# A change to a kernel

A Trainium2 kernel in Tile. Each change is traced through the code before it is run; then its result is given, and at the end why.

## The inputs

From the reference program:

~~~python
D_MODEL = 2048
BATCH = 1
SEQ = 256
DEPTH = 1
MIX_WIDTH = D_MODEL
DIFF_WIDTH = MIX_WIDTH // 2
MLA_WIDTH = MIX_WIDTH - DIFF_WIDTH
DIFF_HEAD_DIM = 64
DIFF_V_DIM = 2 * DIFF_HEAD_DIM
DIFF_HEADS = DIFF_WIDTH // DIFF_V_DIM
DIFF_ROT_DIM = DIFF_HEAD_DIM // 4
ROPE_THETA = 500000.0
LAMBDA_INIT_STD = 0.1
MLA_V_DIM = 128
MLA_HEADS = MLA_WIDTH // MLA_V_DIM
MLA_NOPE_DIM = 128
MLA_ROPE_DIM = 64
MLA_ROPE_THETA = 10000.0
Q_LORA_RANK = D_MODEL // 4
KV_LORA_RANK = D_MODEL // 8
D_FF = 4 * D_MODEL
Q_BLOCK = 128
NORM_EPS = 1e-6
N_MOD = 6
DIFF_Q_COLS = DIFF_HEADS * 2 * DIFF_HEAD_DIM
DIFF_K_COLS = DIFF_HEADS * 2 * DIFF_HEAD_DIM
DIFF_V_COLS = DIFF_HEADS * DIFF_V_DIM
IN_COLS = DIFF_Q_COLS + DIFF_K_COLS + DIFF_V_COLS + Q_LORA_RANK + KV_LORA_RANK + MLA_ROPE_DIM
HEAD_DIM = 64
A_Q_HEADS = 12
A_KV_HEADS = 4
A_GROUP = A_Q_HEADS // A_KV_HEADS
WINDOW = 128
BLOCK = 128
B_HEADS = 12
C_HEADS = 4
C_HEAD_DIM = 128
MEM_TOKENS = 256
N_BRANCHES = 3
EPS = 1e-6
def setup_inputs(seed=0):
    out = dict(first_inputs(seed))
    for name, value in second_inputs(seed + 1).items():
        if name != "x":
            out[name + "_2"] = value
    return out
def setup_inputs(seed=0):
    import zlib
    import numpy as np
    out = dict(_drawn_inputs(seed))
    spreads = {}
    factors = {'g_norm_mix': 8.0,
     'lambda_q1': 46.634,
     'lambda_k1': 64.0,
     'lambda_q2': 8.0,
     'lambda_k2': 8.0,
     'g_diff_sub': 7.286,
     'g_q_a': 8.0,
     'g_kv_a': 8.0,
     'g_norm_ffn': 3.498,
     'g_final': 2.795,
     'norm_gain_2': 7.348,
     'mem_norm_gain_2': 8.0,
     'q_gain_a_2': 8.0,
     'k_gain_a_2': 8.0,
     'sinks_a_2': 64.0,
     'q_gain_b_2': 8.0,
     'k_gain_b_2': 8.0,
     'q_gain_c_2': 8.0,
     'k_gain_c_2': 8.0}
    for name, (base, spread) in spreads.items():
        noise = np.random.default_rng([zlib.crc32(name.encode()), seed]).standard_normal(out[name].shape)
        drawn = base * np.exp(spread * noise) if base else spread * noise
        out[name] = __import__('jax').numpy.asarray(drawn.astype(out[name].dtype))
    for name, factor in factors.items():
        out[name] = (out[name] * factor).astype(out[name].dtype)
    return out
~~~

## The kernel

This version passes the check below.

~~~python
import math
from contextlib import ExitStack
import numpy as np
import concourse.bass as bass
import concourse.tile as tile
from concourse import mybir
from concourse._compat import with_exitstack
F32 = mybir.dt.float32
F32R = mybir.dt.float32r
I32 = mybir.dt.int32
AF = mybir.ActivationFunctionType
ALU = mybir.AluOpType
AX = mybir.AxisListType
P = 128
T = 256
D = 2048
KT = D // P
EPS = 1e-6
BIG = 1e30
LAMBDA_INIT = 0.8 - 0.6 * float(np.exp(-0.3 * 0))
MLA_H, DIFF_H = 8, 8
A_ORDER = [0, 3, 1, 4, 2, 5, 6, 9, 7, 10, 8, 11]
NG = 4
GK = KT // NG
W_IN_STRIPS = [(512, 2), (320, 2)] + [(512, 2)] * 6
W2_STRIPS = [(512, 2), (512, 2), (268, 2), (512, 2), (512, 2), (512, 2), (384, 2), (384, 2), (512, 2)]
SMALL = {}
_off = 0
for _n, _w in [
    ("c", 16), ("g_mix", 16), ("g_ffn", 16), ("g_final", 16), ("g_norm2", 16), ("g_mem", 16),
    ("b_ada", 96), ("g_q_a", 4), ("g_kv_a", 2), ("g_diff", 1), ("qga", 1), ("kga", 1), ("qgb", 1),
    ("kgb", 1), ("qgc", 1), ("kgc", 1), ("sinks", 12), ("b_forget", 12), ("lam", 256),
]:
    SMALL[_n] = (_off, _w)
    _off += _w
NSMALL = _off
CONST = {}
_off = 0
for _n, _w in [("ident", 128), ("tri", 128), ("rel", 384), ("mask", 384), ("inv", 40)]:
    CONST[_n] = (_off, _w)
    _off += _w
NCONST = _off
def slopes():
    return [float(np.float32(2.0) ** np.float32(-8.0 * h / 12.0)) for h in range(1, 13)]
@with_exitstack
def block_kernel(ctx: ExitStack, tc: tile.TileContext, I: dict, out: bass.AP):
    nc = tc.nc
    PSUM = bass.MemoryType.PSUM
    R = dict(inn=1.0, lat=1.0, att=1.0, out=1.0, out2=1.0, mk=1.0, ff1=0.5, ff2=0.5)
    B = dict(raw=5, mraw=3, gacc=1, hi=4, lo=4, u=47, tmp=5, mm=3, sc=2, tp=2, o=1)
    A = dict(mla=0.8, diff=0.6, a=0.5, c=0.5, b=0.5, fly=5, n1=64)
    cp = ctx.enter_context(tc.tile_pool(name="cp", bufs=1))
    ring = ctx.enter_context(tc.tile_pool(name="ring", bufs=1))
    up = ctx.enter_context(tc.tile_pool(name="up", bufs=1))
    tp = ctx.enter_context(tc.tile_pool(name="tp", bufs=1))
    pp = ctx.enter_context(tc.tile_pool(name="pp", bufs=1, space=PSUM))
    ctx.enter_context(tc.manual_schedule())
    uid = [0]
    def nm(s):
        uid[0] += 1
        return f"{s}_{uid[0]}"
    def U(shape=(P, 512), dt=F32, s="u"):
        return up.tile(list(shape), dt, tag="u", bufs=B["u"], name=nm(s))
    def small(w, s="s"):
        return tp.tile([P, w], F32, tag="small", bufs=16, name=nm(s), padded_shape=[P, 64])
    def tmp(shape=(P, 256), s="t"):
        return tp.tile(list(shape), F32, tag="tmp", bufs=B["tmp"], name=nm(s))
    def bank(tag):
        return pp.tile([P, 512], F32, tag=tag, bufs=B[tag], name=nm(tag))
    consts = cp.tile([P, NCONST], F32, name="consts")
    smalls = cp.tile([P, NSMALL], F32, name="smalls")
    nc.sync.dma_start(smalls, I["smalls"])
    def C(n):
        o, w = CONST[n]
        return consts[:, o:o + w]
    def S(n, i=None):
        o, w = SMALL[n]
        return smalls[:, o:o + w] if i is None else smalls[:, o + i:o + i + 1]
    ident = C("ident")
    ones = cp.tile([P, P], F32, name="ones")
    nc.gpsimd.memset(ones, 1.0)
    neghalf = cp.tile([P, 32], F32, name="neghalf")
    nc.gpsimd.memset(neghalf, -0.5)
    def act(out_, in_, func=AF.Copy, **kw):
        return nc.scalar.activation(out_, in_, func, **kw)
    def ts(out_, in_, s1, op0, s2=None, op1=None, eng=None, **kw):
        eng = eng or nc.vector
        if op1 is None:
            return eng.tensor_scalar(out_, in_, s1, None, op0, **kw)
        return eng.tensor_scalar(out_, in_, s1, s2, op0, op1, **kw)
    def tt(out_, a, b, op, eng=None):
        return (eng or nc.vector).tensor_tensor(out_, a, b, op)
    def stt(out_, a, s, b, op0, op1, eng=None):
        return (eng or nc.vector).scalar_tensor_tensor(out_, a, s, b, op0, op1)
    def f(ap):
        return ap.bitcast(F32)
    def split(act_t, v):
        act(act_t[:, 0:T], v)
        tt(act_t[:, T:2 * T], v, f(act_t[:, 0:T]), ALU.subtract)
    def mm(o, a, b, start, stop, **kw):
        return nc.tensor.matmul(o, a, b, start=start, stop=stop, **kw)
    def tr(o, i):
        return nc.tensor.transpose(o, i, ident)
    main = []
    plan = []
    at = dict(dma=0, rdy=0, take=0)
    raws, ready = {}, {}
    slot = [0]
    waiting = []
    heads, flying = [], []
    pace = dict(mod=1.0, head=0.0)
    credit = dict(mod=0.0, head=0.0)
    def prefetch():
        while at["rdy"] < min(len(plan), at["take"] + B["hi"]):
            while at["dma"] < min(len(plan), at["rdy"] + B["raw"]):
                src, w = plan[at["dma"]]
                raw = ring.tile([P, 1024], F32, tag="raw", bufs=B["raw"], name=nm("raw"))
                nc.sync.dma_start(raw[:, :w], src)
                raws[at["dma"]] = raw
                at["dma"] += 1
            w = plan[at["rdy"]][1]
            raw = raws.pop(at["rdy"])
            hi = ring.tile([P, 1024], F32R, tag="hi", bufs=B["hi"], name=nm("hi"))
            act(hi[:, :w], raw[:, :w])
            lo = ring.tile([P, 1024], F32R, tag="lo", bufs=B["lo"], name=nm("lo"))
            tt(lo[:, :w], raw[:, :w], f(hi[:, :w]), ALU.subtract)
            ready[at["rdy"]] = hi, lo
            at["rdy"] += 1
    def take():
        r = ready.pop(at["take"])
        at["take"] += 1
        return r
    def later(n, fn):
        waiting.append((slot[0] + n, fn))
    def end_slot():
        slot[0] += 1
        due = [w for w in waiting if w[0] <= slot[0]]
        for w in due:
            waiting.remove(w)
            w[1]()
        for g in list(flying):
            if next(g, None) is None:
                flying.remove(g)
        if heads and len(flying) < A["fly"]:
            credit["head"] = min(credit["head"] + pace["head"], 2.0)
            while heads and credit["head"] >= 1.0:
                credit["head"] -= 1.0
                g = heads.pop(0)
                if next(g, None) is not None:
                    flying.append(g)
        credit["mod"] += pace["mod"]
        while credit["mod"] >= 1.0:
            credit["mod"] -= 1.0
            mod_step()
    def idle(n):
        for _ in range(n):
            end_slot()
    def drain():
        while waiting or heads or flying:
            end_slot()
    def do(fn, *a):
        main.append((None, lambda: fn(*a)))
    def run():
        for chunks, g in main:
            if chunks:
                plan.extend(chunks)
        for chunks, g in main:
            if not chunks:
                g()
                continue
            it = g()
            for _ in chunks:
                prefetch()
                next(it)
                end_slot()
    def at_pace(**kw):
        do(lambda: pace.update(kw))
    def ws(srcs, acts, evac, comb=False, w=1024, rows=None):
        def body():
            ps = bank("mm")
            n = len(srcs) * (w // P)
            k = 0
            for c in range(len(srcs)):
                hi, lo = take()
                for j in range(w // P):
                    ws_mm(ps, hi[:, j * P:(j + 1) * P], lo[:, j * P:(j + 1) * P], acts[k], k == 0, k == n - 1, comb)
                    k += 1
                if c == len(srcs) - 1:
                    evac(ps)
                yield 1
        main.append(([(s, w) for s in srcs], body))
    def ws_mm(ps, wh, wl, a, start, stop, comb):
        if comb:
            mm(ps[:, 0:T], wh, a[:, 0:T], start, False)
            mm(ps[:, 0:T], wh, a[:, T:2 * T], False, False)
            mm(ps[:, 0:T], wl, a[:, 0:T], False, stop)
        else:
            mm(ps[:, 0:2 * T], wh, a, start, stop)
            mm(ps[:, 0:T], wl, a[:, 0:T], False, stop, skip_group_check=True)
    def xs(srcs, kpc, n, acts, evac):
        def body():
            ps = [bank("mm"), bank("mm")]
            last = len(srcs) * kpc - 1
            k = 0
            for c in range(len(srcs)):
                hi, lo = take()
                for j in range(kpc):
                    wh, wl = hi[:, j * n:(j + 1) * n], lo[:, j * n:(j + 1) * n]
                    a = acts[k]
                    for t in range(2):
                        ah, al = a[:, t * P:(t + 1) * P], a[:, T + t * P:T + (t + 1) * P]
                        mm(ps[t][:, :n], ah, wh, k == 0, False)
                        mm(ps[t][:, :n], ah, wl, False, False)
                        mm(ps[t][:, :n], al, wh, False, k == last)
                    k += 1
                if c == len(srcs) - 1:
                    evac(ps)
                yield 1
        main.append(([(s, kpc * n) for s in srcs], body))
    def halves(ps, out_):
        t = tmp(s="hv")
        act(t, ps[:, T:2 * T])
        tt(out_, ps[:, 0:T], t, ALU.add)
    def rsqrt(out_, ssq, n, w):
        ts(out_, ssq, 1.0 / n, ALU.mult, EPS, ALU.add, eng=nc.gpsimd)
        tt(out_, out_, neghalf[:, :w], ALU.pow, eng=nc.gpsimd)
    def sums(accs):
        ps = bank("tp")
        for t in range(2):
            for i, a in enumerate(accs):
                mm(ps[:, t:t + 1], a[:, t * P:(t + 1) * P], ones[:, 0:1], i == 0, i == len(accs) - 1)
        o = cp.tile([P, 2], F32, name=nm("cols"))
        nc.vector.tensor_copy(o, ps[:, 0:2])
        return o
    def rstd_cols(accs, n=D):
        o = sums(accs)
        rsqrt(o, o, n, 2)
        return o
    def bcast(cols):
        ps = bank("tp")
        for t in range(2):
            mm(ps[:, t * P:(t + 1) * P], cols[:, t:t + 1].to_broadcast([P, P]), ident, True, True)
        o = tp.tile([P, T], F32, tag="rstdb", bufs=2, name=nm("rstdb"))
        act(o, ps[:, :T])
        return o
    silu = cp.tile([P, 16], F32, name="silu")
    act(silu, S("c"), AF.Exp, scale=-1.0)
    ts(silu, silu, 1.0, ALU.add)
    nc.vector.reciprocal(silu, silu)
    tt(silu, silu, S("c"), ALU.mult)
    B0 = SMALL["b_ada"][0]
    mods, gates = {}, {}
    gsteps = []
    gat = dict(dma=0, step=0)
    graw = {}
    gacc = [None]
    def mod_pair(which, g, gain):
        def fin(acc):
            ps = bank("tp")
            for i in range(2 * GK):
                mm(ps[:, i:i + 1], acc[:, i * P:(i + 1) * P], ones[:, 0:1], True, True)
            o = cp.tile([P, 2 * GK], F32, name=nm("modc"))
            b = B0 + 48 * which + g * GK
            tt(o[:, :GK], ps[:, :GK], smalls[:, b:b + GK], ALU.add)
            tt(o[:, GK:], ps[:, GK:2 * GK], smalls[:, b + 16:b + 16 + GK], ALU.add)
            o1 = SMALL[gain][0] + g * GK
            stt(o[:, GK:], o[:, GK:], 1.0, smalls[:, o1:o1 + GK], ALU.add, ALU.mult)
            mods[which, g] = o
            if which == 0:
                hacts[g] = [mod_act(g * GK + j, o, j, rb[0]) for j in range(GK)]
        gsteps.extend((I["wada_p"][which, g, k], k, fin) for k in range(KT))
    def mod_gate(which):
        o = cp.tile([P, 16], F32, name=nm("gate"))
        b = B0 + 48 * which + 32
        for h in range(2):
            def fin(acc, h=h):
                ps = bank("tp")
                for i in range(8):
                    mm(ps[:, i:i + 1], acc[:, i * P:(i + 1) * P], ones[:, 0:1], True, True)
                tt(o[:, 8 * h:8 * h + 8], ps[:, :8], smalls[:, b + 8 * h:b + 8 * h + 8], ALU.add)
                if h:
                    gates[which] = o
            gsteps.extend((I["wada_g"][which, h, k], k, fin) for k in range(KT))
    def mod_load():
        while gat["dma"] < min(len(gsteps), gat["step"] + B["mraw"]):
            raw = ring.tile([P, 1024], F32, tag="mraw", bufs=B["mraw"], name=nm("mraw"))
            nc.sync.dma_start(raw, gsteps[gat["dma"]][0])
            graw[gat["dma"]] = raw
            gat["dma"] += 1
    def mod_step():
        i = gat["step"]
        if i >= len(gsteps):
            return
        mod_load()
        raw = graw.pop(i)
        _, k, fin = gsteps[i]
        gat["step"] += 1
        if k == 0:
            gacc[0] = ring.tile([P, 1024], F32, tag="gacc", bufs=B["gacc"], name=nm("gacc"))
            ts(gacc[0], raw, silu[:, 0:1], ALU.mult)
        else:
            stt(gacc[0], raw, silu[:, k:k + 1], gacc[0], ALU.mult, ALU.add)
        mod_load()
        if k == KT - 1:
            acc = gacc[0]
            later(1, lambda: fin(acc))
    def need(d, key):
        while key not in d:
            if not any(w for w in waiting):
                mod_step()
            for w in list(waiting):
                waiting.remove(w)
                w[1]()
        return d[key]
    for g in range(NG):
        mod_pair(0, g, "g_mix")
    mod_gate(0)
    for g in range(NG):
        mod_pair(1, g, "g_ffn")
    mod_gate(1)
    def qk_norm(src, w, d):
        nh = w // d
        o = U(s="qn")
        act(o[:, :w], src, AF.Square)
        ss = small(nh)
        nc.vector.tensor_reduce(ss, o[:, :w].rearrange("p (h d) -> p h d", d=d), AX.X, ALU.add)
        rsqrt(ss, ss, d, nh)
        tt(o[:, :w].rearrange("p (h d) -> p h d", d=d), src.rearrange("p (h d) -> p h d", d=d),
           ss.unsqueeze(2).to_broadcast([P, nh, d]), ALU.mult)
        return o
    def to_fm(srcs, c0, gain):
        ps = bank("tp")
        for b in range(2):
            for t in range(2):
                tr(ps[:, b * T + t * P:b * T + (t + 1) * P], srcs[t][:, c0 + b * P:c0 + (b + 1) * P])
        o = U(s="fm")
        if gain is None:
            act(o, ps)
        else:
            act(o, ps, AF.Copy, scale=gain)
        return o
    def sq_acc(acc, src, first):
        sq = U(s="sq2")
        act(sq, src, AF.Square)
        if first:
            tt(acc, sq[:, 0:T], sq[:, T:2 * T], ALU.add, eng=nc.gpsimd)
        else:
            tt(acc, acc, sq[:, 0:T], ALU.add, eng=nc.gpsimd)
            tt(acc, acc, sq[:, T:2 * T], ALU.add, eng=nc.gpsimd)
    xT = cp.tile([P, KT, T], F32, name="xT")
    for q in range(4):
        nc.sync.dma_start(xT[:, 4 * q:4 * q + 4, :], I["xT"][q].rearrange("p (k t) -> p k t", t=T))
    nc.sync.dma_start(consts, I["consts"])
    posi = cp.tile([P, 2], I32, name="posi")
    nc.sync.dma_start(posi, I["pos"])
    mod_load()
    ps0 = bank("tp")
    for q in range(8):
        sq = U(s="sqx")
        act(sq, xT[:, 2 * q:2 * q + 2, :].rearrange("p k t -> p (k t)"), AF.Square)
        for j in range(2):
            for t in range(2):
                k = 2 * q + j
                mm(ps0[:, t:t + 1], sq[:, j * T + t * P:j * T + (t + 1) * P], ones[:, 0:1], k + t == 0, k == KT - 1,
                   skip_group_check=True)
    rx = cp.tile([P, 2], F32, name="rx")
    nc.vector.tensor_copy(rx, ps0[:, 0:2])
    rsqrt(rx, rx, D, 2)
    rb = [bcast(rx)]
    def mod_act(k, col, j, r):
        t = tmp(s="ma")
        stt(t, xT[:, k, :], col[:, GK + j:GK + j + 1], r, ALU.mult, ALU.mult)
        a = U(dt=F32R, s="hact")
        act(a[:, 0:T], t, AF.Identity, bias=col[:, j:j + 1])
        stt(a[:, T:], t, col[:, j:j + 1], f(a[:, 0:T]), ALU.add, ALU.subtract)
        return a
    posf = cp.tile([P, 2], F32, name="posf")
    cosT = cp.tile([P, 2, 40], F32, name="cosT")
    sinT = cp.tile([P, 2, 40], F32, name="sinT")
    lam = cp.tile([P, 1], F32, name="lam")
    gdiff = cp.tile([P, 1], F32, name="gdiff")
    def tables():
        nc.vector.tensor_copy(posf, posi)
        TWO_PI = 2.0 * math.pi
        c1 = 6.28125
        c2 = math.floor((TWO_PI - c1) * 2**19) / 2**19
        c3 = TWO_PI - c1 - c2
        MAGIC = 1.5 * 2**23
        PIF = 3.1415925
        ang = small(40)
        for t in range(2):
            ts(ang, C("inv"), posf[:, t:t + 1], ALU.mult)
            for dst, ph in ((sinT, 0.0), (cosT, 0.25)):
                n = small(40)
                ts(n, ang, 1.0 / TWO_PI, ALU.mult, ph, ALU.add)
                ts(n, n, MAGIC, ALU.add)
                ts(n, n, -MAGIC, ALU.add)
                r = small(40)
                stt(r, n, -c1, ang, ALU.mult, ALU.add)
                stt(r, n, -c2, r, ALU.mult, ALU.add)
                stt(r, n, -c3, r, ALU.mult, ALU.add)
                ts(r, r, ph * TWO_PI, ALU.add)
                ts(r, r, PIF, ALU.min, -PIF, ALU.max)
                act(dst[:, t, :], r, AF.Sin)
        le = small(2)
        o0, _ = SMALL["lam"]
        for i in range(2):
            lp = small(64)
            tt(lp, smalls[:, o0 + 128 * i:o0 + 128 * i + 64], smalls[:, o0 + 128 * i + 64:o0 + 128 * i + 128], ALU.mult)
            nc.vector.tensor_reduce(le[:, i:i + 1], lp, AX.X, ALU.add)
        act(le, le, AF.Exp)
        tt(lam, le[:, 1:2], le[:, 0:1], ALU.subtract)
        ts(lam, lam, -LAMBDA_INIT, ALU.add)
        ts(gdiff, S("g_diff"), 1.0 - LAMBDA_INIT, ALU.mult)
    def rope(x3, nh, half, t, c0, eng):
        x1, x2 = x3[:, :, 0:half], x3[:, :, half:2 * half]
        cb = cosT[:, t, c0:c0 + half].unsqueeze(1).to_broadcast([P, nh, half])
        sb = sinT[:, t, c0:c0 + half].unsqueeze(1).to_broadcast([P, nh, half])
        w = nh * half
        ta, tb = tmp(s="ra"), tmp(s="rb")
        a3 = ta[:, :w].rearrange("p (h d) -> p h d", d=half)
        b3 = tb[:, :w].rearrange("p (h d) -> p h d", d=half)
        tt(a3, x1, sb, ALU.mult, eng)
        tt(b3, x2, sb, ALU.mult, eng)
        tt(x1, x1, cb, ALU.mult, eng)
        tt(x1, x1, b3, ALU.subtract, eng)
        tt(x2, x2, cb, ALU.mult, eng)
        tt(x2, x2, a3, ALU.add, eng)
    hacts = {}
    proj = {}
    class Late:
        def __init__(self, fn):
            self.fn = fn
        def __getitem__(self, i):
            return self.fn()[i]
    def in_strip(g, s):
        n, kpc = W_IN_STRIPS[s]
        src = I["win"] if n == 512 else I["win_b"]
        si = s if s < 1 else (0 if s == 1 else s - 1)
        def evac(ps):
            for t in range(2):
                if g == 0:
                    proj[s, t] = U(s="proj")
                    act(proj[s, t][:, :n], ps[t][:, :n])
                else:
                    tt(proj[s, t][:, :n], ps[t][:, :n], proj[s, t][:, :n], ALU.add)
        xs([src[si, (g * GK) // kpc + i] for i in range(GK // kpc)], kpc, n, Late(lambda: hacts[g]), evac)
    for _ in range(12):
        mod_step()
    tables()
    at_pace(mod=R["inn"])
    for g in range(NG):
        do(lambda g=g: need(hacts, g))
        for s in range(8 if g < NG - 1 else 2):
            in_strip(g, s)
    cqs = cp.tile([P, 4], F32, name="cqs")
    krT = [None]
    krd = []
    def lat_norm():
        for t in range(2):
            for i, (s, w) in enumerate(((0, 512), (1, 256))):
                sq = U(s="sql")
                act(sq[:, :w], proj[s, t][:, :w], AF.Square, accum_out=cqs[:, 2 * i + t:2 * i + t + 1])
        rsqrt(cqs[:, 0:2], cqs[:, 0:2], 512, 2)
        rsqrt(cqs[:, 2:4], cqs[:, 2:4], 256, 2)
        for t in range(2):
            act(proj[0, t], proj[0, t], AF.Copy, scale=cqs[:, t:t + 1])
            ts(proj[1, t][:, :256], proj[1, t][:, :256], cqs[:, 2 + t:3 + t], ALU.mult)
            kp = proj[1, t][:, 256:320].rearrange("p (h d) -> p h d", d=64)
            rope(kp, 1, 32, t, 0, nc.gpsimd)
            kr = tmp((P, 128), s="krd")
            nc.gpsimd.tensor_copy(kr[:, 0:64], proj[1, t][:, 256:320])
            nc.gpsimd.tensor_copy(kr[:, 64:128], proj[1, t][:, 256:320])
            krd.append(kr)
    def lat_act(s, k, gcol):
        ps = bank("tp")
        for t in range(2):
            tr(ps[:, t * P:(t + 1) * P], proj[s, t][:, k * P:(k + 1) * P])
        a = U(dt=F32R, s="lact")
        act(a[:, 0:T], ps[:, :T], AF.Copy, scale=gcol)
        stt(a[:, T:], ps[:, :T], gcol, f(a[:, 0:T]), ALU.mult, ALU.subtract)
        return a
    ckv, cq = [], []
    def lat_acts():
        cq.extend(lat_act(0, k, S("g_q_a", k)) for k in range(4))
        ckv.extend(lat_act(1, k, S("g_kv_a", k)) for k in range(2))
        ps = bank("tp")
        for t in range(2):
            tr(ps[:, t * P:(t + 1) * P], krd[t])
        krT[0] = U((P, T), s="krT")
        act(krT[0], ps[:, :T])
    qr, qrT, vm = [], [], []
    qnT, knT = {}, {}
    def qr_evac(ps):
        for t in range(2):
            o = U(s="qr")
            act(o, ps[t])
            rope(o.rearrange("p (h d) -> p h d", d=64), 8, 32, t, 0, nc.vector)
            qr.append(o)
    def lat_chunk(src, dst, acts, h0, nk):
        def body():
            hi, lo = take()
            n = 8 // nk
            for i in range(n):
                if i % 2 == 0:
                    o = U(s="nope")
                ps = bank("mm")
                for k in range(nk):
                    c = (i * nk + k) * P
                    ws_mm(ps, hi[:, c:c + P], lo[:, c:c + P], acts[k], k == 0, k == nk - 1, True)
                dst[h0 + i] = o[:, (i % 2) * T:(i % 2) * T + T]
                act(dst[h0 + i], ps[:, 0:T])
            yield 1
        main.append(([(src, 1024)], body))
    def kn_chunk(h2):
        lat_chunk(I["wkvb_k"][h2], knT, ckv, 4 * h2, 2)
    def qn_chunk(h2):
        lat_chunk(I["wqb_n"][h2], qnT, cq, 2 * h2, 4)
    def v_chunk(s):
        def evac(ps):
            vs = []
            for t in range(2):
                o = U(s="vm")
                act(o, ps[t])
                vs.append(o)
            vm.append(vs)
        xs([I["wkvb_v"][s]], 2, 512, ckv, evac)
    def exps(sc, scale):
        m = small(2)
        nc.vector.tensor_reduce(m, sc.rearrange("p (q k) -> p q k", k=T), AX.X, ALU.max, negate=True)
        ts(m, m, scale, ALU.mult)
        e = U(s="e")
        sm = small(2)
        for q in range(2):
            act(e[:, q * T:(q + 1) * T], sc[:, q * T:(q + 1) * T], AF.Exp, scale=scale, bias=m[:, q:q + 1],
                accum_out=sm[:, q:q + 1])
        return e, sm
    def pT(e):
        ps = bank("tp")
        for k in range(2):
            for q in range(2):
                tr(ps[:, k * T + q * P:k * T + (q + 1) * P], e[:, q * T + k * P:q * T + (k + 1) * P])
        o = U(s="pT")
        act(o, ps)
        return o
    def full_att(parts, scale, v, vc, done):
        sc = bank("sc")
        for q in range(2):
            for i, (qT, kT) in enumerate(parts):
                mm(sc[:, q * T:(q + 1) * T], qT[:, q * P:(q + 1) * P], kT, i == 0, i == len(parts) - 1)
        e, r = exps(sc, scale)
        yield 1
        nc.vector.reciprocal(r, r)
        for q in range(2):
            ts(e[:, q * T:(q + 1) * T], e[:, q * T:(q + 1) * T], r[:, q:q + 1], ALU.mult)
        yield 1
        pt = pT(e)
        yield 1
        o = bank("o")
        for k in range(2):
            mm(o[:, :T], v[k][:, vc:vc + P], pt[:, k * T:(k + 1) * T], k == 0, k == 1)
        done(o)
    mix = [None] * 16
    def mla_head(h):
        r0 = 64 * (h % 2)
        qr_ = qrT[h // 4][r0:r0 + 64, ((h // 2) % 2) * T:((h // 2) % 2) * T + T]
        def done(o):
            mix[8 + h] = U(dt=F32R, s="mix")
            split(mix[8 + h], o[:, :T])
        yield from full_att([(qnT[h], knT[h]), (qr_, krT[0][r0:r0 + 64, :])], 192 ** -0.5, vm[h // 4], (h % 4) * P, done)
    dqT, dkT = {}, {}
    def diff_rope(s):
        for t in range(2):
            rope(proj[s, t].rearrange("p (h d) -> p h d", d=64), 8, 8, t, 32, nc.vector)
    def diff_fm(s):
        dst, h0 = (dqT, 4 * (s - 2)) if s < 4 else (dkT, 4 * (s - 4))
        for b in range(2):
            o = to_fm([proj[s, 0], proj[s, 1]], 256 * b, None)
            for i in range(2):
                dst[h0 + 2 * b + i] = o[:, i * T:(i + 1) * T]
    def diff_head(h):
        es = []
        for c in range(2):
            sc = bank("sc")
            for q in range(2):
                mm(sc[:, q * T:(q + 1) * T], dqT[h][64 * c:64 * c + 64, q * P:(q + 1) * P],
                   dkT[h][64 * c:64 * c + 64, :], True, True)
            es.append(exps(sc, 64 ** -0.5))
        (e0, r0), (e1, r1) = es
        yield 1
        nc.vector.reciprocal(r0, r0)
        nc.vector.reciprocal(r1, r1)
        ts(r1, r1, lam, ALU.mult)
        for q in range(2):
            sl = slice(q * T, (q + 1) * T)
            ts(e0[:, sl], e0[:, sl], r0[:, q:q + 1], ALU.mult)
            stt(e0[:, sl], e1[:, sl], r1[:, q:q + 1], e0[:, sl], ALU.mult, ALU.add)
        yield 1
        pt = pT(e0)
        yield 1
        ps = bank("o")
        vs = proj[6 + h // 4, 0], proj[6 + h // 4, 1]
        vc = (h % 4) * P
        for q in range(2):
            for k in range(2):
                mm(ps[:, q * P:(q + 1) * P], pt[:, k * T + q * P:k * T + (q + 1) * P], vs[k][:, vc:vc + P],
                   k == 0, k == 1)
        o = U((P, T), s="od")
        act(o, ps[:, :T])
        ss = small(2)
        sq = tmp(s="sqd")
        for q in range(2):
            act(sq[:, q * P:(q + 1) * P], o[:, q * P:(q + 1) * P], AF.Square, accum_out=ss[:, q:q + 1])
        rsqrt(ss, ss, P, 2)
        yield 1
        for q in range(2):
            ts(o[:, q * P:(q + 1) * P], o[:, q * P:(q + 1) * P], ss[:, q:q + 1], ALU.mult)
        yield 1
        ps = bank("tp")
        for q in range(2):
            tr(ps[:, q * P:(q + 1) * P], o[:, q * P:(q + 1) * P])
        a = U(dt=F32R, s="mix")
        act(a[:, 0:T], ps[:, :T], AF.Copy, scale=gdiff)
        stt(a[:, T:], ps[:, :T], gdiff, f(a[:, 0:T]), ALU.mult, ALU.subtract)
        mix[h] = a
    def resid(ps, gate, k):
        stt(xT[:, k, :], ps[:, 0:T], gate[:, k:k + 1], xT[:, k, :], ALU.mult, ALU.add)
        stt(xT[:, k, :], ps[:, T:2 * T], gate[:, k:k + 1], xT[:, k, :], ALU.mult, ALU.add)
    def sumsq(accs, src, k, scale=None):
        kw = {} if scale is None else {"scale": scale}
        if k in (0, KT - 1):
            accs.append(tp.tile([P, T], F32, tag="accs", bufs=4, name=nm("acc")))
            act(accs[-1], src, AF.Square, **kw)
        else:
            t = tmp(s="sqs")
            act(t, src, AF.Square, **kw)
            tt(accs[0], accs[0], t, ALU.add, eng=nc.gpsimd)
    macts, memr = [], []
    memacc = cp.tile([P, T], F32, name="memacc")
    def mem_prep():
        raws_ = {}
        first = not memr
        macts.clear()
        for q in range(9):
            if q < 8:
                raws_[q] = U(s="mem")
                nc.sync.dma_start(raws_[q], I["memT"][q])
            if q:
                raw = raws_.pop(q - 1)
                for j in range(2):
                    k = 2 * q - 2 + j
                    a = U(dt=F32R, s="mact")
                    act(a[:, 0:T], raw[:, j * T:(j + 1) * T], AF.Copy, scale=S("g_mem", k))
                    stt(a[:, T:], raw[:, j * T:(j + 1) * T], S("g_mem", k), f(a[:, 0:T]), ALU.mult, ALU.subtract)
                    macts.append(a)
                if first:
                    sq_acc(memacc, raw, q == 1)
            yield 1
        if first:
            yield 1
            memr.append(rstd_cols([memacc]))
    mkT, mv = [], []
    def mem_strip(s):
        def evac(ps):
            kn = []
            for t in range(2):
                o = U(s="mkv")
                ts(o, ps[t], memr[0][:, t:t + 1], ALU.mult)
                if s == 0:
                    kn.append(qk_norm(o, 512, P))
                else:
                    mv.append(o)
            if s == 0:
                later(2, lambda: mkT.extend([to_fm(kn, 0, S("kgc")), to_fm(kn, 256, S("kgc"))]))
        xs([I["wmem"][s, i] for i in range(8)], 2, 512, macts, evac)
    do(lat_norm)
    at_pace(mod=R["lat"])
    for s in (2, 4):
        in_strip(NG - 1, s)
    do(lat_acts)
    xs([I["wqb_r"][i] for i in range(2)], 2, 512, cq, qr_evac)
    kn_chunk(0)
    qn_chunk(0)
    do(lambda: qrT.extend([to_fm(qr, 0, None), to_fm(qr, 256, None)]))
    v_chunk(0)
    do(lambda: heads.extend([mla_head(h) for h in range(8)]))
    at_pace(head=A["mla"], mod=R["att"])
    qn_chunk(1)
    kn_chunk(1)
    do(lambda: [diff_rope(s) for s in (2, 4)])
    qn_chunk(2)
    v_chunk(1)
    qn_chunk(3)
    do(lambda: [diff_fm(s) for s in (2, 4)])
    for s in (3, 5):
        in_strip(NG - 1, s)
        do(diff_rope, s)
    do(lambda: heads.extend([diff_head(h) for h in range(8)]))
    in_strip(NG - 1, 6)
    do(lambda: [diff_fm(s) for s in (3, 5)])
    in_strip(NG - 1, 7)
    at_pace(head=A["diff"], mod=R["out"])
    half = {}
    def wait_heads(n):
        while sum(m is None for m in mix[8:]) > 0:
            end_slot()
    do(wait_heads, 0)
    def store_half(nb):
        def evac(ps):
            if nb % 2 == 0:
                half[nb // 2] = U(s="half")
            act(half[nb // 2][:, (nb % 2) * T:(nb % 2) * T + T], ps[:, :T])
        return evac
    for nb in range(16):
        ws([I["wout"][nb, 1]], Late(lambda: mix[8:]), store_half(nb), True)
    do(drain)
    do(need, gates, 0)
    at_pace(mod=R["out2"])
    do(lambda: heads.append(mem_prep()))
    at_pace(head=1.0)
    acc1 = []
    def add_half(nb):
        def evac(ps):
            h = half[nb // 2][:, (nb % 2) * T:(nb % 2) * T + T]
            tt(h, ps[:, :T], h, ALU.add)
            stt(xT[:, nb, :], h, gates[0][:, nb:nb + 1], xT[:, nb, :], ALU.mult, ALU.add)
            sumsq(acc1, xT[:, nb, :], nb)
        return evac
    for nb in range(16):
        ws([I["wout"][nb, 0]], mix, add_half(nb), True)
    do(drain)
    facts = []
    def f_acts(gs):
        for g in gs:
            col = need(mods, (1, g))
            facts.extend([mod_act(g * GK + j, col, j, rb[0]) for j in range(GK)])
    def ff_norm():
        r = rstd_cols(acc1)
        def fin():
            rb[0] = bcast(r)
            later(1, lambda: f_acts([0, 1]))
        later(1, fin)
    do(lambda: later(1, ff_norm))
    at_pace(mod=R["mk"])
    mem_strip(0)
    do(drain)
    at_pace(mod=R["ff1"])
    hid = {}
    def hid_at(i):
        return hid[i // 2][:, (i % 2) * T:(i % 2) * T + T]
    def ff1_half(i):
        def evac(ps):
            if i % 2 == 0:
                hid[i // 2] = U(s="hid")
            act(hid_at(i), ps[:, 0:T])
        ws([I["wff1"][i, 0]], facts, evac, True)
    def ff1_rest(i, full):
        def evac(ps):
            if full and i % 2 == 0:
                hid[i // 2] = U(s="hid")
            h = hid_at(i)
            if full:
                act(h, ps[:, 0:T], AF.Relu)
            else:
                tt(h, ps[:, 0:T], h, ALU.add)
                act(h, h, AF.Relu)
            act(h, h, AF.Square)
        if full:
            ws([I["wff1"][i, 0], I["wff1"][i, 1]], facts, evac, True)
        else:
            ws([I["wff1"][i, 1]], Late(lambda: facts[8:]), evac, True)
    N1 = A["n1"]
    for i in range(N1):
        if i == N1 - 1:
            do(f_acts, [2, 3])
        ff1_half(i)
    for i in range(64):
        ff1_rest(i, i >= N1)
    do(need, gates, 1)
    aa = {}
    def ff_acts(q, ks):
        for k in ks:
            a = U(dt=F32R, s="ffa")
            split(a, hid_at(16 * q + k))
            aa[q, k] = a
    gg = cp.tile([P, 16], F32, name="gg")
    acc1b, acc2 = [], []
    do(lambda: tt(gg, S("g_final"), S("g_norm2"), ALU.mult))
    at_pace(head=0.5)
    do(ff_acts, 0, range(16))
    for q in range(4):
        for nb in range(16):
            def evac(ps, q=q, nb=nb):
                resid(ps, gates[1], nb)
                if q == 3:
                    sumsq(acc1b, xT[:, nb, :], nb)
                    sumsq(acc2, xT[:, nb, :], nb, S("g_final", nb))
            if q < 3 and nb == 13:
                do(ff_acts, q + 1, range(6))
            if q == 3 and nb == 4:
                do(lambda: heads.append(mem_prep()))
            ws([I["wff2"][q, nb, 0], I["wff2"][q, nb, 1]], Late(lambda q=q: [aa[q, k] for k in range(16)]), evac)
        if q < 3:
            do(ff_acts, q + 1, range(6, 16))
    do(drain)
    hn, rbs = [], []
    r2 = cp.tile([P, 2], F32, name="r2")
    def norm2():
        r1, s2 = rstd_cols(acc1b), sums(acc2)
        tt(r2, s2, r1, ALU.mult)
        tt(r2, r2, r1, ALU.mult)
        rsqrt(r2, r2, D, 2)
        tt(r2, r2, r1, ALU.mult)
        def fin():
            rbs.extend([bcast(r1), bcast(r2)])
            later(1, lambda: mk_hn(range(0, 8)))
            later(2, lambda: mk_hn(range(8, 16)))
        later(1, fin)
    def mk_hn(ks):
        for k in ks:
            t = tmp(s="hn")
            stt(t, xT[:, k, :], gg[:, k:k + 1], rbs[1], ALU.mult, ALU.mult)
            a = U(dt=F32R, s="hn")
            split(a, t)
            hn.append(a)
    def x2_block(k):
        stt(xT[:, k, :], xT[:, k, :], S("g_final", k), rbs[0], ALU.mult, ALU.mult)
    do(lambda: later(1, norm2))
    mem_strip(1)
    do(drain)
    def strip2(s, evac):
        n, kpc = W2_STRIPS[s]
        key, i = {512: ("w2a", [0, 1, 3, 4, 5, 8]), 268: ("w2b", [2]), 384: ("w2c", [6, 7])}[n]
        i = i.index(s)
        xs([I[key][i, c] for c in range(8)], kpc, n, hn, evac)
    def win_norm(s, d, fms):
        def evac(ps):
            qn = [qk_norm(ps[t], 512, d) for t in range(2)]
            later(2, lambda: [dst.append(to_fm(qn, c, g)) for dst, c, g in fms])
        strip2(s, evac)
    qaT, kaT, qcT, qbT, kbT = [], [], [], [], []
    va = []
    fb = cp.tile([P, 2, 12], F32, name="fb")
    lf = cp.tile([P, 2, 12], F32, name="lf")
    cq8 = cp.tile([P, 2, 12], F32, name="cq8")
    ckT = cp.tile([12, T], F32, name="ckT")
    SEG = ((0, P), (P, 3 * P))
    SL = slopes()
    sc64 = 64 ** -0.5
    def va_evac(ps):
        vv = U(s="va")
        for t in range(2):
            va.append(vv[:, t * T:(t + 1) * T])
            act(va[t], ps[t][:, :256])
            tt(fb[:, t, :], ps[t][:, 256:268], S("b_forget"), ALU.add)
    win_norm(0, 64, [(qaT, 0, S("qga")), (qaT, 256, S("qga"))])
    win_norm(1, 64, [(qaT, 0, S("qga")), (kaT, 256, S("kga"))])
    strip2(2, va_evac)
    win_norm(8, P, [(qcT, 0, S("qgc")), (qcT, 256, S("qgc"))])
    yo = {}
    pair_o = {}
    def tri_rest(e, v, vc, h, done):
        ps = bank("tp")
        for b in range(3):
            tr(ps[:, b * P:(b + 1) * P], e[:, b * P:(b + 1) * P])
        pt = U(s="pt3")
        act(pt[:, 0:3 * P], ps[:, 0:3 * P])
        yield 1
        i = h % 2
        if i == 0:
            pair_o[0] = bank("o")
        o, r0 = pair_o[0], 64 * i
        mm(o[r0:r0 + 64, 0:T], v[0][:, vc:vc + 64], pt[:, 0:T], True, True)
        mm(o[r0:r0 + 64, P:T], v[1][:, vc:vc + 64], pt[:, T:3 * P], False, True, skip_group_check=True)
        if i:
            done(o)
    def y_tile(b):
        if b // 2 not in yo:
            yo[b // 2] = U(s="yo")
        return yo[b // 2][:, (b % 2) * T:(b % 2) * T + T]
    def a_head(n):
        pr, r0 = n // 2, 64 * (n % 2)
        h = A_ORDER[n]
        qT = qaT[pr // 2][r0:r0 + 64, (pr % 2) * T:(pr % 2) * T + T]
        kb = (h // 3) // 2
        sc = bank("sc")
        mm(sc[:, 0:P], qT[:, 0:P], kaT[0][r0:r0 + 64, kb * T:kb * T + P], True, True)
        mm(sc[:, P:3 * P], qT[:, P:T], kaT[0][r0:r0 + 64, kb * T:kb * T + T], True, True)
        e = U(s="ea")
        stt(e[:, 0:3 * P], C("rel"), -SL[h] / sc64, sc[:, 0:3 * P], ALU.mult, ALU.add)
        m, sm, sk = small(2), small(2), small(2)
        for q, (a0, a1) in enumerate(SEG):
            nc.vector.tensor_reduce(m[:, q:q + 1], e[:, a0:a1], AX.X, ALU.max)
        ts(m, m, sc64, ALU.mult, S("sinks", h), ALU.max)
        ts(sk, m, -1.0, ALU.mult, S("sinks", h), ALU.add)
        ts(m, m, -1.0, ALU.mult)
        for q, (a0, a1) in enumerate(SEG):
            act(e[:, a0:a1], e[:, a0:a1], AF.Exp, scale=sc64, bias=m[:, q:q + 1], accum_out=sm[:, q:q + 1])
        act(sk, sk, AF.Exp)
        yield 1
        tt(sm, sm, sk, ALU.add)
        nc.vector.reciprocal(sm, sm)
        for q, (a0, a1) in enumerate(SEG):
            ts(e[:, a0:a1], e[:, a0:a1], sm[:, q:q + 1], ALU.mult)
        yield 1
        yield from tri_rest(e, va, (h // 3) * 64, n, lambda o: act(y_tile(pr), o[:, :T]))
    def c_head(h):
        sl = slice((h % 2) * T, (h % 2) * T + T)
        yield from full_att([(qcT[h // 2][:, sl], mkT[h // 2][:, sl])], P ** -0.5, mv, h * P,
                            lambda o: act(y_tile(12 + h), o[:, :T]))
    def forget():
        fbf, lff = fb.rearrange("p t h -> p (t h)"), lf.rearrange("p t h -> p (t h)")
        u, w, l = small(24), small(24), small(24)
        stt(u, fbf, -1.0, fbf, ALU.mult, ALU.min)
        act(u, u, AF.Exp)
        ts(w, u, 1.0, ALU.add)
        act(l, w, AF.Ln)
        stt(u, w, -1.0, u, ALU.add, ALU.subtract)
        nc.vector.reciprocal(w, w)
        tt(u, u, w, ALU.mult)
        tt(l, l, u, ALU.subtract)
        stt(lff, fbf, 0.0, l, ALU.min, ALU.subtract)
    def forget2():
        tri = C("tri")
        ps = bank("tp")
        mm(ps[:, 0:12], tri, lf[:, 0, :], True, True)
        mm(ps[:, 16:28], ones, lf[:, 0, :], True, False)
        mm(ps[:, 16:28], tri, lf[:, 1, :], False, True)
        for t in range(2):
            ts(cq8[:, t, :], ps[:, 16 * t:16 * t + 12], 1.0 / sc64, ALU.mult)
        ps = bank("tp")
        mm(ps[:12, 0:P], lf[:, 0, :], tri, True, True)
        mm(ps[:12, P:T], lf[:, 0, :], ones, True, False)
        mm(ps[:12, P:T], lf[:, 1, :], tri, False, True)
        ts(ckT, ps[:12, 0:T], -1.0 / sc64, ALU.mult)
    vb = [[], []]
    def b_head(h):
        pr, r0 = h // 2, 64 * (h % 2)
        qT = qbT[pr // 2][r0:r0 + 64, (pr % 2) * T:(pr % 2) * T + T]
        kT = kbT[pr // 2][r0:r0 + 64, (pr % 2) * T:(pr % 2) * T + T]
        sc = bank("sc")
        sel = consts[0:12, h:h + 1].to_broadcast([12, P])
        mm(sc[:, 0:P], qT[:, 0:P], kT[:, 0:P], True, False)
        mm(sc[:, 0:P], sel, ckT[:, 0:P], False, True)
        mm(sc[:, P:3 * P], qT[:, P:T], kT, True, False)
        mm(sc[:, P:3 * P], sel, ckT, False, True)
        e = U(s="eb")
        m, sm = small(2), small(2)
        for q, (a0, a1) in enumerate(SEG):
            stt(e[:, a0:a1], sc[:, a0:a1], cq8[:, q, h:h + 1], C("mask")[:, a0:a1], ALU.add, ALU.add)
            nc.vector.tensor_reduce(m[:, q:q + 1], e[:, a0:a1], AX.X, ALU.max)
        ts(m, m, -sc64, ALU.mult)
        for q, (a0, a1) in enumerate(SEG):
            act(e[:, a0:a1], e[:, a0:a1], AF.Exp, scale=sc64, bias=m[:, q:q + 1], accum_out=sm[:, q:q + 1])
        yield 1
        nc.vector.reciprocal(sm, sm)
        for q, (a0, a1) in enumerate(SEG):
            ts(e[:, a0:a1], e[:, a0:a1], sm[:, q:q + 1], ALU.mult)
        yield 1
        yield from tri_rest(e, vb[h // 6], (h % 6) * 64, h, lambda o: act(y_tile(6 + pr), o[:, :T]))
    at_pace(head=A["a"])
    do(forget)
    do(lambda: later(3, lambda: heads.extend([a_head(n) for n in range(12)] + [c_head(h) for h in range(4)])))
    do(lambda: later(3, forget2))
    win_norm(3, 64, [(qbT, 0, S("qgb")), (qbT, 256, S("qgb"))])
    win_norm(4, 64, [(qbT, 0, S("qgb")), (kbT, 256, S("kgb"))])
    win_norm(5, 64, [(kbT, 0, S("kgb")), (kbT, 256, S("kgb"))])
    for s in range(2):
        def evac(ps, s=s):
            for t in range(2):
                o = U(s="vb")
                act(o[:, :384], ps[t][:, :384])
                vb[s].append(o)
        strip2(6 + s, evac)
    do(lambda: heads.extend([b_head(h) for h in range(12)]))
    at_pace(head=A["b"])
    zt = {}
    for nb in range(16):
        def evac(ps, nb=nb):
            if nb % 2 == 0:
                zt[nb // 2] = U(s="z")
            halves(ps, zt[nb // 2][:, (nb % 2) * T:(nb % 2) * T + T])
        ws([I["wz"][nb, 0], I["wz"][nb, 1]], hn, evac)
        if nb >= 12:
            do(lambda nb=nb: [x2_block(k) for k in range(4 * nb - 48, 4 * nb - 44)])
    ya = []
    def y_acts(b):
        z, y = zt[b], yo[b]
        tt(y, y, z, ALU.mult)
        act(z, z, AF.Sigmoid)
        tt(y, y, z, ALU.mult)
        for i in range(2):
            a = U(dt=F32R, s="ya")
            split(a, y[:, i * T:(i + 1) * T])
            ya.append(a)
    yt = []
    BR = ((0, 6), (6, 12), (12, 16))
    gs = {}
    def gate(nb, b):
        def evac(ps):
            g = tp.tile([P, T], F32, tag="g", bufs=3, name=nm("g"))
            halves(ps, g)
            act(g, g, AF.Sigmoid)
            gs[nb, b] = g
        ws([I["wg"][nb, b, 0], I["wg"][nb, b, 1]], hn, evac)
    def branch(nb):
        def body():
            ps = None
            for c in range(2):
                hi, lo = take()
                for k in range(8 * c, 8 * c + 8):
                    b = 0 if k < 6 else 1 if k < 12 else 2
                    k0, k1 = BR[b]
                    if k == k0:
                        ps = bank("mm")
                    j = (k % 8) * P
                    ws_mm(ps, hi[:, j:j + P], lo[:, j:j + P], ya[k], k == k0, k == k1 - 1, False)
                    if k == k1 - 1:
                        u = tmp(s="ub")
                        halves(ps, u)
                        tt(gs[nb, b], gs[nb, b], u, ALU.mult)
                        if b:
                            tt(gs[nb, 0], gs[nb, 0], gs[nb, b], ALU.add)
                if c:
                    a = U(dt=F32R, s="yt")
                    split(a, gs[nb, 0])
                    yt.append(a)
                yield 1
        main.append(([(I["wbr"][nb, c], 1024) for c in range(2)], body))
    do(drain)
    for nb in range(16):
        for b in range(3):
            gate(nb, b)
            if nb == 0:
                do(lambda b=b: [y_acts(i) for i in range(3 * b, min(8, 3 * b + 3))])
        branch(nb)
    for nb in range(16):
        def evac(ps, nb=nb):
            o = tmp(s="out")
            tt(o, ps[:, 0:T], xT[:, nb, :], ALU.add)
            tt(o, ps[:, T:2 * T], o, ALU.add)
            nc.sync.dma_start(out[nb], o)
        ws([I["wout2"][nb, 0], I["wout2"][nb, 1]], yt, evac)
    run()
def _ws(w):
    k, n = w.shape
    kc = min(8, k // P)
    return np.ascontiguousarray(
        w.reshape(k // (kc * P), kc, P, n // P, P).transpose(3, 0, 2, 1, 4).reshape(n // P, k // (kc * P), P, kc * P))
def _xs(w, n, kpc):
    k, nn = w.shape
    return np.ascontiguousarray(
        w.reshape(k // (kpc * P), kpc, P, nn // n, n).transpose(3, 0, 2, 1, 4).reshape(nn // n, k // (kpc * P), P, kpc * n))
def _cols(v):
    return np.asarray(v).reshape(-1, P).T
def _rep(v):
    v = np.asarray(v).reshape(1, -1)
    return np.broadcast_to(v, (P, v.shape[1]))
def _fm(x, n):
    return np.ascontiguousarray(x.T.reshape(KT // n, n, P, T).transpose(0, 2, 1, 3).reshape(KT // n, P, n * T))
def _constants():
    c = np.zeros((P, NCONST), np.float32)
    def put(n, v):
        o, w = CONST[n]
        c[:, o:o + w] = v
    put("ident", np.eye(P))
    i = np.arange(P)
    put("tri", (i[:, None] <= i[None, :]))
    d = (i[:, None] - i[None, :]).astype(np.float32)
    cur = np.where(d >= 0, d, BIG)
    prev = np.where(d + P < P, d + P, BIG)
    put("rel", np.concatenate([cur, prev, cur], 1))
    m = np.where(d >= 0, 0.0, -BIG)
    put("mask", np.concatenate([m, np.zeros_like(m), m], 1))
    f32 = np.float32
    def inv(dim, theta):
        e = np.arange(0, dim, 2, dtype=f32) / f32(dim)
        return (f32(1.0) / np.power(f32(theta), e).astype(f32)).astype(f32)
    put("inv", np.concatenate([inv(64, 10000.0), inv(16, 500000.0)])[None, :])
    return c
def pack(i):
    g = {k: np.asarray(v) for k, v in i.items()}
    A = {}
    sm = np.zeros((P, NSMALL), np.float32)
    def put(n, v):
        o, w = SMALL[n]
        sm[:, o:o + w] = v
    put("c", _cols(g["c"][0]))
    put("g_mix", _cols(g["g_norm_mix"][0]))
    put("g_ffn", _cols(g["g_norm_ffn"][0]))
    put("g_final", _cols(g["g_final"]))
    put("g_norm2", _cols(g["norm_gain_2"][0]))
    put("g_mem", _cols(g["mem_norm_gain_2"][0]))
    put("b_ada", _cols(g["b_ada"][0]))
    put("g_q_a", _cols(g["g_q_a"][0]))
    put("g_kv_a", _cols(g["g_kv_a"][0]))
    put("g_diff", _cols(g["g_diff_sub"][0]))
    for n, s in (("qga", "q_gain_a_2"), ("kga", "k_gain_a_2"), ("qgb", "q_gain_b_2"), ("kgb", "k_gain_b_2")):
        put(n, np.concatenate([g[s][0], g[s][0]])[:, None])
    put("qgc", _cols(g["q_gain_c_2"][0]))
    put("kgc", _cols(g["k_gain_c_2"][0]))
    put("sinks", _rep(g["sinks_a_2"][0]))
    put("b_forget", _rep(g["b_forget_2"][0]))
    put("lam", _rep(np.concatenate([g[n][0] for n in ("lambda_q1", "lambda_k1", "lambda_q2", "lambda_k2")])))
    A["smalls"] = sm
    A["consts"] = _constants()
    A["pos"] = np.ascontiguousarray(g["positions"][0].reshape(2, P).T)
    A["xT"] = _fm(g["x"][0], 4)
    A["memT"] = _fm(g["mem_2"][0], 2)
    wa = g["w_ada"][0].reshape(KT, P, 6, D)
    pair = wa.reshape(KT, P, 2, 3, NG, GK * P)[:, :, :, 0:2]
    A["wada_p"] = np.ascontiguousarray(pair.transpose(2, 4, 0, 1, 3, 5).reshape(2, NG, KT, P, 2 * GK * P))
    gate = wa.reshape(KT, P, 2, 3, 2, 1024)[:, :, :, 2]
    A["wada_g"] = np.ascontiguousarray(gate.transpose(2, 3, 0, 1, 4))
    wi = g["w_in"][0]
    A["win"] = _xs(np.concatenate([wi[:, 3072:3584], wi[:, :3072]], 1), 512, 2)
    A["win_b"] = _xs(wi[:, 3584:3904], 320, 2)
    wq = g["w_q_b"][0].reshape(512, MLA_H, 192)
    A["wqb_n"] = np.ascontiguousarray(
        wq[:, :, :128].reshape(4, P, 4, 2, P).transpose(2, 1, 3, 0, 4).reshape(4, P, 1024))
    A["wqb_r"] = _xs(wq[:, :, 128:].reshape(512, 512), 512, 2)[0]
    wk = g["w_kv_b"][0].reshape(256, MLA_H, 256)
    A["wkvb_k"] = np.ascontiguousarray(
        wk[:, :, :128].reshape(2, P, 2, 4, P).transpose(2, 1, 3, 0, 4).reshape(2, P, 1024))
    A["wkvb_v"] = _xs(wk[:, :, 128:].reshape(256, 1024), 512, 2)[:, 0]
    A["wout"] = _ws(g["w_out"][0])
    A["wff1"] = _ws(g["w_ff1"][0])
    w2 = g["w_ff2"][0]
    A["wff2"] = np.stack([_ws(w2[2048 * q:2048 * (q + 1)]) for q in range(4)])
    A["wmem"] = _xs(g["w_mem_kv_2"][0], 512, 2)
    wi = g["w_in_2"][0]
    off = np.cumsum([0, 768, 256, 256, 768, 768, 768, 768, 768, 12, 512, 512, 6144])
    seg = [wi[:, off[j]:off[j + 1]] for j in range(12)]
    qa, ka, va, za, qb, kb, vb, zb, fb, qc, zc, gl = seg
    def perm(w, axis):
        s = list(w.shape)
        s[axis:axis + 1] = [12, 64]
        return np.take(w.reshape(s), A_ORDER, axis=axis).reshape(w.shape)
    A["w2a"] = _xs(np.concatenate([perm(qa, 1), ka, qb, kb, qc], 1), 512, 2)
    A["w2b"] = _xs(np.concatenate([va, fb], 1), 268, 2)
    A["w2c"] = _xs(vb, 384, 2)
    A["wz"] = _ws(np.concatenate([perm(za, 1), zb, zc], 1))
    A["wg"] = np.ascontiguousarray(_ws(gl).reshape(3, 16, 2, P, 1024).transpose(1, 0, 2, 3, 4))
    A["wbr"] = _ws(np.concatenate([perm(g["w_branch_a_2"][0], 0), g["w_branch_b_2"][0], g["w_branch_c_2"][0]], 0))
    A["wout2"] = _ws(g["w_out_2"][0])
    return A
def build(shapes):
    import concourse.bacc as bacc
    nc = bacc.Bacc("TRN2", target_bir_lowering=False, num_devices=1)
    I = {}
    for n, (shape, dt) in shapes.items():
        I[n] = nc.dram_tensor(f"in_{n}", shape, dt, kind="ExternalInput").ap()
    out = nc.dram_tensor("out", (16, P, T), F32, kind="ExternalOutput").ap()
    with tile.TileContext(nc) as tc:
        block_kernel(tc, I, out)
    return nc
def kernel(**inputs):
    from concourse.bass_utils import run_bass_kernel_spmd
    A = pack(inputs)
    nc = build({n: (a.shape, mybir.dt.from_np(a.dtype)) for n, a in A.items()})
    r = run_bass_kernel_spmd(nc, [{f"in_{n}": a for n, a in A.items()}], core_ids=[0])
    o = r.results[0]["out"]
    return np.ascontiguousarray(o.reshape(D, T).T).reshape(1, T, D)
~~~

## The check

Each version is built for the chip and then run in the instruction-level simulator with its race detector on. The run must end, and the outputs must be finite and agree with the reference within bounds. A version can fail by a data race, a semaphore race, a deadlock, NaN or inf, wrong values, a read of memory that it has not written, or a refusal by the build. The simulator fills memory that was never written with NaN and refuses most reads of bytes that still belong to an earlier tile. Tile gives a tile its slot at its first write; tiles of one tag take their slots in the order in which the code first writes them, while other ready work may be reordered; a deadlock over slots is found when the kernel is built. The race detector takes semaphore waits and drains, with what follows from them, as order. Queue order serves between TensorE's matmuls and transposes, except in the row-tile case below; on another engine it does not order a compute instruction's write after an earlier compute instruction's read, whatever the distance. It also counts as data races, when nothing orders them, two engines on one PSUM bank and 32-partition quadrant, reads included; two matmuls from different row tiles of one tiling mode into one bank and quadrant; and two Pool instructions in which different Q7 cores both read or both write the same 16 partitions, the cores being counted from each operand's start partition. A wait on an engine's compute instruction covers its earlier compute instructions. Most reads of SBUF or PSUM bytes last written under another tensor's name are refused, padding included.

## Change 1, to the kernel above

~~~diff
--- before.py
+++ after.py
@@ -47,7 +47,7 @@
     nc = tc.nc
     PSUM = bass.MemoryType.PSUM
     R = dict(inn=1.0, lat=1.0, att=1.0, out=1.0, out2=1.0, mk=1.0, ff1=0.5, ff2=0.5)
-    B = dict(raw=5, mraw=3, gacc=1, hi=4, lo=4, u=47, tmp=5, mm=3, sc=2, tp=2, o=1)
+    B = dict(raw=5, mraw=3, gacc=2, hi=4, lo=4, u=47, tmp=5, mm=3, sc=2, tp=2, o=1)
     A = dict(mla=0.8, diff=0.6, a=0.5, c=0.5, b=0.5, fly=5, n1=64)
     cp = ctx.enter_context(tc.tile_pool(name="cp", bufs=1))
     ring = ctx.enter_context(tc.tile_pool(name="ring", bufs=1))
@@ -62,7 +62,7 @@
     def U(shape=(P, 512), dt=F32, s="u"):
         return up.tile(list(shape), dt, tag="u", bufs=B["u"], name=nm(s))
     def small(w, s="s"):
-        return tp.tile([P, w], F32, tag="small", bufs=16, name=nm(s), padded_shape=[P, 64])
+        return tp.tile([P, w], F32, tag="small", bufs=15, name=nm(s), padded_shape=[P, 40])
     def tmp(shape=(P, 256), s="t"):
         return tp.tile(list(shape), F32, tag="tmp", bufs=B["tmp"], name=nm(s))
     def bank(tag):
@@ -303,7 +303,7 @@
         mod_load()
         if k == KT - 1:
             acc = gacc[0]
-            later(1, lambda: fin(acc))
+            later(3, lambda: fin(acc))
     def need(d, key):
         while key not in d:
             if not any(w for w in waiting):
@@ -405,7 +405,7 @@
         le = small(2)
         o0, _ = SMALL["lam"]
         for i in range(2):
-            lp = small(64)
+            lp = tmp((P, 64))
             tt(lp, smalls[:, o0 + 128 * i:o0 + 128 * i + 64], smalls[:, o0 + 128 * i + 64:o0 + 128 * i + 128], ALU.mult)
             nc.vector.tensor_reduce(le[:, i:i + 1], lp, AX.X, ALU.add)
         act(le, le, AF.Exp)
@@ -629,7 +629,7 @@
     def sumsq(accs, src, k, scale=None):
         kw = {} if scale is None else {"scale": scale}
         if k in (0, KT - 1):
-            accs.append(tp.tile([P, T], F32, tag="accs", bufs=4, name=nm("acc")))
+            accs.append(tp.tile([P, T], F32, tag="accs", bufs=3, name=nm("acc")))
             act(accs[-1], src, AF.Square, **kw)
         else:
             t = tmp(s="sqs")
~~~

### Trace

1. The diff, in order.
   - `gacc=2`: tag "gacc" gains one [P,1024] F32 slot.
   - `small`: 16 to 15 slots, padding 64 to 40 columns.
   - `later(3, ...)`: `fin(acc)` runs three slots after a group's last step.
   - `lp = tmp((P, 64))`: moves from tag "small" to tag "tmp".
   - "accs": 4 to 3 slots of [P,256].

2. Space per partition.
   - Tag u is 47*2048 = 96256.
   - Ring is 20480+12288+8192+16384+16384 = 73728.
   - Pool tp is 15*160+5120+2048+3072+3072 = 15712.
   - Pool cp holds consts 4256, smalls 1940, xT 16384, ones 512, ckT and memacc 1024 each, cos/sin 640, and small columns. It comes to 26796, or about 27072 with each tile rounded to 32 bytes.
   - The total is 212768 against about 208 KiB, so it fits narrowly. The Trainium skill's SBUF page gives that limit as approximate.

3. Does any `small` exceed 40 columns? The widths are 2, 4, 8, 24 and 40. The only 64 was `lp`, now in a 256-column tag. `tt(lp, ...)` writes all 64 columns before `tensor_reduce` reads them. In `tables()`, `ang`, `n`, `r` and `le` stay far below 15 live. Up to five flying heads hold about two statistics each, plus a transient `m`, and diff heads hold four only at the start. This closes.

4. Does the delayed `fin` read an overwritten accumulator? Group i ends at `k == KT - 1` and group i+1 takes the other slot at its `k == 0`. Group i+2 needs 16 further steps, while `fin` is queued after three slots or earlier by `need`. The captured `acc = gacc[0]` stays the right tile. Closed.

5. Does the delay upset consumers? Twelve steps precede the strips, and `need(hacts, 0)` takes step 16. Sixteen slots at pace 1 reach step 32, where the fin is still pending, and `need(hacts, 1)` fires it at once. Groups 2 and 3 end at 48 and 64 likewise. Later, `gates` and `mods` are fetched through `need`, and `drain` empties `waiting`.

6. Can `need` inside `f_acts` remove an entry that `end_slot` still holds in `due`, raising on `waiting.remove`? `f_acts` due at slot F is appended at F-1. A fin due at F is appended at F-3, so it stands earlier in `due` and has already run. A fin due later is not in `due`. Closed.

7. "accs" by hand. `acc1` takes slots 0 and 1 at nb 0 and 15; `rstd_cols(acc1)` reads both long before wff2. In q == 3, nb 0, `acc1b[0]` takes slot 2 and `acc2[0]` slot 0. At nb 15 `acc1b[1]` takes slot 1, and `acc2[1]` finds none free: four tiles are live in code order. It must await the matmuls of `rstd_cols(acc1b)`, written later in `norm2`.

8. Is that a cycle? The ScalarE Square for `acc2[1]` waits for PE to finish reading an `acc1b` tile. PE before that runs `mem_strip(1)` chunk 0. Its `hi`/`lo` were made earlier: before the preceding chunk `prefetch` kept `at["take"] + B["hi"]`, four ahead, so they precede `acc2[1]` on ScalarE. `macts` start at nb 4 and finish nine trips of `mem_prep` well before the end. The two "mm" banks need only earlier evacuations, which are VectorE `resid` calls.

9. `sums(acc1b)` then needs a "tp" bank, last read long before, and `acc1b[1]`, written before `acc2[1]`. Its matmuls do not read `acc2`. VectorE may be held at `lo` of the new prefetch, behind ScalarE's `hi`, but those matmuls do not need that `lo`; the `o` copy comes after them. Once they end, `acc1b` is released, `acc2[1]` is written, and `sums(acc2)` follows. No cycle arises with each engine in code order.

10. The remaining doubt is `tc.manual_schedule()`: a single global order would leave `acc2[1]` without a slot at the build. The printed lines do not show such an order. Slots are given at first write, and other ready work may go ahead.

11. Forecast: a pass, narrowly. The riskiest new access is the write of `acc2[1]`, closed by `mm(ps[:, t:t + 1], a[:, t * P:(t + 1) * P], ...)` on `acc1b`, which depends on nothing behind it. The strongest alternative is a slot deadlock at the build; the small space margin ranks after it.

Verdict before the run: it passes the check (chance of passing: 57 in 100).

### Result

The version passed the check.

## Why change 1 passed

A near version deadlocked:

~~~text
DeadlockException: Deadlock detected!
Tile mraw_522_2236 (needed by I-2237, InstDMACopy from kernel.py::287) is waiting for a slot of tag 'mraw' of pool 'ring' (bufs=3); all of that tag's slots are held by mraw_474_2046, mraw_488_2101, mraw_507_2186.
Tile gacc_521_2234 (needed by I-2235, InstTensorScalarPtr from kernel.py::89) is waiting for a slot of tag 'gacc' of pool 'ring' (bufs=1); all of that tag's slots are held by gacc_363_1580.
Tile tp_542_2318 (needed by I-2319, InstMatmult from kernel.py::103) is waiting for a slot of tag 'tp' of pool 'pp' (bufs=2); all of that tag's slots are held by tp_538_2304, tp_540_2311.
[cut]
~~~

From that version to this one:

~~~diff
--- before.py
+++ after.py
@@ -48,5 +48,5 @@
     PSUM = bass.MemoryType.PSUM
     R = dict(inn=1.0, lat=1.0, att=1.0, out=1.0, out2=1.0, mk=1.0, ff1=0.5, ff2=0.5)
-    B = dict(raw=5, mraw=3, gacc=1, hi=4, lo=4, u=47, tmp=5, mm=3, sc=2, tp=2, o=1)
+    B = dict(raw=5, mraw=3, gacc=2, hi=4, lo=4, u=47, tmp=5, mm=3, sc=2, tp=2, o=1)
     A = dict(mla=0.8, diff=0.6, a=0.5, c=0.5, b=0.5, fly=5, n1=64)
     cp = ctx.enter_context(tc.tile_pool(name="cp", bufs=1))
@@ -63,5 +63,5 @@
         return up.tile(list(shape), dt, tag="u", bufs=B["u"], name=nm(s))
     def small(w, s="s"):
-        return tp.tile([P, w], F32, tag="small", bufs=16, name=nm(s), padded_shape=[P, 64])
+        return tp.tile([P, w], F32, tag="small", bufs=15, name=nm(s), padded_shape=[P, 40])
     def tmp(shape=(P, 256), s="t"):
         return tp.tile(list(shape), F32, tag="tmp", bufs=B["tmp"], name=nm(s))
@@ -406,5 +406,5 @@
         o0, _ = SMALL["lam"]
         for i in range(2):
-            lp = small(64)
+            lp = tmp((P, 64))
             tt(lp, smalls[:, o0 + 128 * i:o0 + 128 * i + 64], smalls[:, o0 + 128 * i + 64:o0 + 128 * i + 128], ALU.mult)
             nc.vector.tensor_reduce(le[:, i:i + 1], lp, AX.X, ALU.add)
@@ -630,5 +630,5 @@
         kw = {} if scale is None else {"scale": scale}
         if k in (0, KT - 1):
-            accs.append(tp.tile([P, T], F32, tag="accs", bufs=4, name=nm("acc")))
+            accs.append(tp.tile([P, T], F32, tag="accs", bufs=3, name=nm("acc")))
             act(accs[-1], src, AF.Square, **kw)
         else:
~~~

The easiest break is the delayed `fin`. `mod_step` queues it with `later(3, ...)`. In `end_slot` the due entries run before `mod_step`, so a delay of 1 put `fin` ahead of the next group's first write. At pace 1.0 a delay of 3 lets the next group's k = 0 and k = 1 come first.

With `gacc=1`, that k = 0 write on VectorE needs the slot whose last readers, the `fin` matmuls, are issued later. The near version's message shows this: `gacc_521_2234` waits while `gacc_363_1580` holds the only slot, and a matmul waits for `tp` banks. Likely VectorE stops there and the tensor queue stalls before reaching `fin`; the message is cut. The boundaries at steps 16, 32, 48 and 64 are flushed by `need(hacts, g)`, so the first exposed one is likely step 80, inside `mod_gate(0)`.

`gacc=2` holds it: the new group takes the other slot, and the old one is wanted again only 16 steps later, after `fin`.

The second slot costs 4096 bytes. The smaller `small` and `accs` tags return 1696 and 1024, and moving `lp` makes 40 columns enough. The deciding rule, slots given at first write, is from the check's text.

On a chip. No chip run of this version is shown, and a pass in the simulator leaves that open.

The trace in hindsight. The forecast was right. Step 4 decided it: two slots, with 16 further steps before reuse. It asked about overwriting, while one slot in fact gives a deadlock, but the same count closes both. No step of it fails. The recount gives 212768 bytes with rounding to 32, narrowly under about 208 KiB; that rounding was a guess, and the pass shows only that the build found room. The doubt in step 10 is settled for this build: `acc2[1]` got its slot from three, as steps 7 to 9 argued. The near version does not test that point, since it had four "accs" slots.

To carry over. When a callback that reads a pooled tile is delayed, count how many first writes of the same tag now come before it in code order, and compare that with `bufs`. Then add up the bytes that any extra slot costs.
